# A change to a kernel

A Trainium2 kernel in raw Bass. Each change is traced through the code before it is run; then its result is given, and at the end why.

## The inputs

From the reference program:

~~~python
D_MODEL = 2048
BATCH = 1
SEQ = 256
DEPTH = 2
N_META = 16
HEAD_DIM = 64
SSM_WIDTH = D_MODEL // 2
SSM_GROUP = 16
SSM_GROUPS = SSM_WIDTH // SSM_GROUP
SSM_STATE = 64
FOX_WIDTH = D_MODEL // 4
FOX_HEADS = FOX_WIDTH // HEAD_DIM
DSA_WIDTH = D_MODEL - SSM_WIDTH - FOX_WIDTH
DSA_HEADS = DSA_WIDTH // HEAD_DIM
KV_RANK = D_MODEL // 16
IDX_HEADS = 16
IDX_DIM = 64
TOPK_MAX = 256
ROPE_THETA = 500000.0
ROT_DIM = HEAD_DIM // 4
D_FF = 11 * D_MODEL // 4
CONV_WIDTH = 3
Q_BLOCK = 128
LN_EPS = 1e-5
RMS_EPS = 1e-6
NEG_INF = -1e30
DT_MIN = 0.001
DT_MAX = 0.1
ALPHA = (2.0 * DEPTH) ** 0.25
BETA = (8.0 * DEPTH) ** -0.25
IN_SPLITS = (SSM_WIDTH, FOX_WIDTH, FOX_WIDTH, FOX_WIDTH, FOX_HEADS, DSA_WIDTH, KV_RANK,
             IDX_HEADS * IDX_DIM, IDX_DIM, IDX_HEADS)
IN_WIDTH = sum(IN_SPLITS)
SPLIT_POINTS = tuple(int(s) for s in np.cumsum(IN_SPLITS)[:-1])
GROUP_SPLIT_POINTS = (SSM_WIDTH, SSM_WIDTH + FOX_WIDTH)
kernel_name = 'hybrid_s5_fox_dsa_trunk'
~~~

The reference program's inputs, by name, type and shape:

~~~text
x: float32 [1, 256, 2048]
meta_tokens: float32 [16, 2048]
ln_in_g: float32 [2048]
ln_in_b: float32 [2048]
w_in: float32 [2, 2048, 4312]
ssm_lam_re: float32 [2, 64, 64]
ssm_lam_im: float32 [2, 64, 64]
ssm_log_dt: float32 [2, 64]
ssm_b_re: float32 [2, 64, 64, 16]
ssm_b_im: float32 [2, 64, 64, 16]
ssm_c_re: float32 [2, 64, 16, 64]
ssm_c_im: float32 [2, 64, 16, 64]
ssm_d: float32 [2, 1024]
ssm_glu_w: float32 [2, 1024, 1024]
ssm_glu_b: float32 [2, 1024]
fox_f_bias: float32 [2, 8]
kv_norm_g: float32 [2, 128]
w_kv_up: float32 [2, 128, 1024]
mix_norm_g: float32 [2, 2048]
w_out: float32 [2, 2048, 2048]
ln1_g: float32 [2, 2048]
ln1_b: float32 [2, 2048]
w_up: float32 [2, 2048, 11264]
conv_w: float32 [2, 3, 11264]
conv_b: float32 [2, 11264]
w_down: float32 [2, 5632, 2048]
ln2_g: float32 [2, 2048]
ln2_b: float32 [2, 2048]
~~~

## The kernel

This version passes the check below. Parts that the changes do not touch are left out, as marked.

~~~python
from contextlib import ExitStack
import concourse.bass as bass
import numpy as np
from concourse import mybir
F32 = mybir.dt.float32
F32R = mybir.dt.float32r
ALU = mybir.AluOpType
ACT = mybir.ActivationFunctionType
AX_X = mybir.AxisListType.X
P = 128
D_MODEL, SEQ, N_META, DEPTH = 2048, 256, 16, 2
NT = SEQ + N_META
HEAD = 64
SSM_W, GROUP, STATE = D_MODEL // 2, 16, 64
HEADS = 8
KV_RANK = 128
IDX_HEADS = 16
# ... lines 18 to 22 left out
HALF_PI = 1.5707963
TAKEN = -3e38
SCALE = HEAD ** -0.5
TWO_PI_LOW = 6.283185
ROUND = 12582912.0
DT = D_MODEL // P
FT = D_FF // P
UT = SSM_W // P
ST = SSM_W // GROUP * STATE // P
MASK_T = 96
# ... lines 33 to 35 left out
SLOTS = 4
PHASES = {"in": (15, DT // KB, 1), "glu": (4, UT // KB, 4), "late": (2, DT // KB, 2), "gated": (8, UT // KB, 4),
# ... lines 38 to 56 left out
CH = 4
NJ = NT // CH
PW = CH + 1
# ... lines 60 to 82 left out
def side_bank(kind, n):
    return 2 + SIDE.index((kind, n)) % 2
CHUNKS = DT // 2
# ... lines 86 to 91 stand in the diff
    kind, i = n // (HEADS * NQ), n % (HEADS * NQ)
    return kind, 2 * (i // (2 * NQ)) + i % 2, i % (2 * NQ) // 2
def index_unit(n):
# ... lines 95 to 97 left out
Y_BANKS = (2, 2, 2, 4, 5, 6)
# ... lines 99 to 109 left out
for _name, _cols in (("ident", P), ("ones", P), ("perm", P), ("rope_c", NT), ("rope_s", NT), ("time", NT),
                     ("causal", MASK_T), ("sel", 2 * HEADS), ("later", NT // 2)):
    CONST[_name] = (_at, _cols)
    _at += _cols
# ... lines 114 to 127 stand in the diff
            return ctx.enter_context(nc.semaphore(name))
        base = (nc.sbuf_base + 63) // 64 * 64
        cursor = {"at": base}
        def place(name, shape, dt=F32, at=None):
            size = 4 * int(np.prod(shape[1:]))
            where = cursor["at"] if at is None else at
            t = nc.alloc_sbuf_tensor_at(name, shape, dt, offset=where)
            if at is None:
                cursor["at"] += (size + 31) // 32 * 32
            return t, where + (size + 31) // 32 * 32
# ... lines 138 to 141 left out
        par, _ = place("par", [P, PARAM_COLS])
# ... lines 143 to 153 left out
        w_lo, e = place("w_lo", [P, SLOTS, KB, 2 * P], F32R, at=e)
        w_lo_end = e
        hsum, e2 = place("hsum", [P, 2, NT], at=ffn_end)
        pivot, _ = place("pivot", [P, NT], at=e2)
        assert e <= nc.sbuf_usable_end, (e, nc.sbuf_usable_end)
# ... lines 159 to 166 stand in the diff
        in_lo = [place("in_lo_a", [P, SLOTS // 2, KB, 2 * P], F32R, at=e)[0]]
        yssm, e = place("yssm", [P, UT, NT], at=e)
        gated_w = [place(f"gated_w{b}", [P, KB, 2 * P], F32R, at=a)[0] for b, a in enumerate(
# ... lines 170 to 176 stand in the diff
        mixer_end = e
        sq_out, _ = place("sq_out", [P, DT, NT], at=mixer_end)
        v_tok, e = place("v_tok", [P, 2, NQ, 512], at=mixer_end)
# ... lines 180 to 190 left out
        y_at = (end - DT * NT * 4) // 32 * 32
        assert e <= y_at and w_lo_end <= y_at
        y_hi, e = place("y_hi", [P, DT, NT], F32R, at=y_at)
        b_st, e = place("b_st", [P, UT, 2, 4, GROUP], at=mixer_end)
        c_st, e = place("c_st", [P, UT, 2, 4, GROUP], at=e)
        abp, e = place("abp", [P, CH, 2, 4, 2 * GROUP], at=e)
        cap, e = place("cap", [P, 2, 2, 4, PW, 2 * GROUP], at=e)
        kexp, e = place("kexp", [P, CH, 4, 2 * GROUP], at=e)
# ... lines 199 to 218 stand in the diff
            return cst[0:rows, at:at + (cols or n)]
        def rope_tile(r):
            if r < 9:
                return proj[:, IQ0 + r - 1 if r else IK, :]
# ... lines 223 to 228 stand in the diff
            return first_group((n - 1) // 2, "out" if n % 2 else "down") + g + 3
        def w_low(phase, slot):
            if phase == "in":
# ... lines 232 to 235 left out
        def param(name, at, n=1, rows=P):
            o = PARAM[name][0] + at
            return par[0:rows, o:o + n]
        w_loaded = [sem(f"w_loaded{s}") for s in range(SLOTS)]
        block_used = sem("block_used")
# ... lines 241 to 246 stand in the diff
        first_sum, pivot_made, spread_made, mean_summed = sem("first_sum"), sem("pivot_made"), sem("spread_made"), sem("mean_summed")
        h_summed, sq_summed, scaled = sem("h_summed"), sem("sq_summed"), sem("scaled")
        h_made, xhi_made, xlo_made = sem("h_made"), sem("xhi_made"), sem("xlo_made")
        dt_made, freq_made, trig_made, c_made = (sem(n) for n in ("dt_made", "freq_made", "trig_made", "c_made"))
        turns_made, table_made, abs_made, zeroed = (sem(n) for n in ("turns_made", "table_made", "abs_made", "zeroed"))
        abp_made, abt_mm, abt_made, cap_made, k_mm, kexp_made, skip_made = (sem(n) for n in (
            "abp_made", "abt_mm", "abt_made", "cap_made", "k_mm", "kexp_made", "skip_made"))
        p_made, p_read, s_made, y_mm, y_read = (sem(n) for n in ("p_made", "p_read", "s_made", "y_mm", "y_read"))
        gelu_made, sig_made, glu_made, glu_sq, glu_ms, glu_sd, ymul = (sem(n) for n in (
            "gelu_made", "sig_made", "glu_made", "glu_sq", "glu_ms", "glu_sd", "ymul"))
        glu_summed = sem("glu_summed")
        rot_made, roped = sem("rot_made"), sem("roped")
        ckv_sq, ckv_ms, ckv_sd, ckv_normed, kv_mm, kv_made = (sem(n) for n in (
            "ckv_sq", "ckv_ms", "ckv_sd", "ckv_normed", "kv_mm", "kv_made"))
        f_neg, f_exp, f_ln, cum_made = sem("f_neg"), sem("f_exp"), sem("f_ln"), sem("cum_made")
        vt_made, fox_v_made, dsa_v_made = sem("vt_made"), sem("fox_v_made"), sem("dsa_v_made")
        iwt_made, iw_made = sem("iwt_made"), sem("iw_made")
        idx_mm, idx_relu, idx_used, bias_made = sem("idx_mm"), sem("idx_relu"), sem("idx_used"), sem("bias_made")
        score_made, max_made, prob_made, ptr_made, pt_made, o_made, den_made, o_read = (sem(n) for n in (
            "score_made", "max_made", "prob_made", "ptr_made", "pt_made", "o_made", "den_made", "o_read"))
        ysq, ysd, ynorm, yt_mm, yt_made = (sem(n) for n in ("ysq", "ysd", "ynorm", "yt_mm", "yt_made"))
        yhi_made, ylo_made = sem("yhi_made"), sem("ylo_made")
        cpar_made, conv_a, conv1_made, gate_made = sem("cpar_made"), sem("conv_a"), sem("conv1_made"), sem("gate_made")
        prod_made, ghi_made, g_made = sem("prod_made"), sem("ghi_made"), sem("g_made")
        dve_step = sem("dve_step")
        stored = sem("stored")
        block = ctx.enter_context(nc.Block())
        @block.sync
# ... lines 275 to 283 stand in the diff
                for first, last, free, count in ((mixer, gates, in_lo_made, first_low(l, "in")),
                                                 (gates, ffn, block_used, gates - SLOTS),
                                                 (ffn, end_at, lo_made, first_low(l, "late"))):
                    with sp.Fori(0, (last - first) // SLOTS) as it:
                        for b in range(SLOTS):
                            src = stream[bass.ds(it * SLOTS + (first + b), 1), :, :].rearrange("a p (k m) -> p (a k) m", k=KB)
                            sp.wait_ge(free, it * SLOTS + (count + b + 1))
                            sp.dma_start(raw[:, b, :, :], src).then_inc(w_loaded[b], 16)
            for c in range(4):
                sp.wait_ge(h_made, CHUNKS * 2 * DEPTH + 2 * (c + 1))
                sp.dma_start(out[:, 4 * c:4 * c + 4, :], h[:, 4 * c:4 * c + 4, :]).then_inc(stored, 16)
            sp.wait_ge(stored, 64)
        @block.gpsimd
        def _(pool):
            nc.gpsimd.memset(ones[:, :], 1.0).then_inc(ones_made, 1)
            for l in range(DEPTH):
                if l:
                    pool.wait_ge(mean_made, 2 * l + 1)
                else:
                    pool.wait_ge(par_loaded, 16)
# ... lines 304 to 314 left out
        def _(pe):
            def query_t0(l):
                return LAST_T0[0] if l == DEPTH - 1 else 0
            def products(l, phase, rhs, ready, t0=0, wide=None):
                groups, blocks, body = PHASES[phase]
# ... lines 320 to 388 left out
            def first_norm_sums():
# ... lines 390 to 401 left out
                pe.wait_ge(sq_summed, 1)
# ... lines 403 to 405 left out
            def layer_norm_sums(n):
                last = [(h, DT - 2), (h, DT - 1)]
                folded = [(hsum, 0), (hsum, 1)]
                for i, (part, k) in enumerate(last + folded if n % 2 else folded + last):
                    if k == DT - 2:
                        pe.wait_ge(psum_free, group_done(n, 7))
                    elif k == 0:
# ... lines 413 to 422 stand in the diff
            def decay_transposes(l, m):
                pe.wait_ge(abp_made, l * UT + m + 1)
                if l * UT + m:
                    pe.wait_ge(p_read, l * UT + m)
                for i in range(2 * CH):
                    mm = pe.transpose(ps[:, 4 + i // 4, i % 4 * P:i % 4 * P + P],
                                      abp[:, i // 2, i % 2, :, :].rearrange("p e q -> p (e q)"), const("ident"))
# ... lines 430 to 723 left out
        def _(act):
            def cast(l, phase, n, loop=0):
# ... lines 726 to 728 left out
                if b >= SLOTS:
                    act.wait_ge(block_used, loop + (b - SLOTS + 1))
                act.activation(w_hi[:, slot, :, :], raw[:, slot, :, :], ACT.Copy).then_inc(hi_made, 1)
            def layer_norm(n, gain, shift, following=None):
                if n == 0:
                    for c in range(4):
                        act.wait_ge(centered, c + 1)
                        act.activation(sq_first[:, 4 * c:4 * c + 4, :], h[:, 4 * c:4 * c + 4, :], ACT.Square).then_inc(squared, 1)
# ... lines 737 to 741 left out
                act.activation(rstd[:, :], rstd[:, :], ACT.Sqrt, bias=LN_EPS).then_inc(dev_made, 1)
                if n == 0:
                    act.wait_ge(par_loaded, 16)
                for c in range(CHUNKS):
                    act.wait_ge(scaled, CHUNKS * n + c + 1)
                    for k in range(2 * c, 2 * c + 2):
                        last = act.activation(h[:, k, :], h[:, k, :], ACT.Identity, bias=param(shift[0], shift[1] + k),
                                              scale=param(gain[0], gain[1] + k))
                    last.then_inc(h_made, 1)
# ... lines 751 to 753 left out
                    if following and c in (3, 4, 6, 7):
                        cast(*following, SLOTS + (3, 4, 6, 7).index(c))
            def early_square(n):
                act.wait_ge(centered, 4 + n)
# ... lines 758 to 774 stand in the diff
                    act.wait_ge(block_used, first_block(l, "in") + (n + 1 if n >= WOVEN else 6 if n < 6 else 8))
                    dst, src = proj[:, t, :], ps[:, bank, 0:NT]
                    if t < U0 + UT:
# ... lines 778 to 784 left out
                    act.activation(dst, src, ACT.Copy, scale=SCALE if FQ0 <= t < FQ0 + 4 else 1.0).then_inc(in_read, 1)
                def wave_table(m):
# ... lines 787 to 796 left out
                    act.activation(table[:, 0, :, :], turns[:, 1, :, :], ACT.Sin, bias=HALF_PI, scale=-TWO_PI_LOW).then_inc(table_made, 1)
# ... lines 798 to 801 left out
                def read_kernel(m):
                    act.wait_ge(k_mm, l * UT + m + 1)
                    for e in range(4):
                        rows = slice(32 * e, 32 * e + 32)
                        last = act.activation(kexp[rows, :, e, :], ps[rows, 6, 0:P].rearrange("p (k q) -> p k q", k=CH), ACT.Copy)
# ... lines 807 to 859 left out
                def gate_out(g):
                    if g < 4:
                        act.wait_ge(block_used, first_block(l, "glu") + 2 * (g + 1))
                        for j in range(2):
                            sg = act.activation(yssm[:, 2 * g + j, :], ps[:, 2 * (g % 2) + j, 0:NT], ACT.Sigmoid,
                                                bias=param("glu_b", l * UT + 2 * g + j))
# ... lines 866 to 877 left out
                for i in range(16):
                    for n in range(3 * i, 3 * i + 3):
# ... lines 880 to 883 left out
                        act.activation(relu[0:qn, n % 4, 0:qs + qn], ps[0:qn, 4 + n % 4, 0:qs + qn], ACT.Relu,
                                       scale=SCALE).then_inc(idx_relu, 1)
# ... lines 886 to 901 left out
                def output_deviations(kind):
                    act.wait_ge(ysq, 6 * l + NQ * (kind + 1))
                    for q in range(NQ):
                        n = NQ * kind + q
                        qn = QT[q][1]
                        act.activation(stat[0:qn, 4, n:n + 1], stat[0:qn, 3, n:n + 1], ACT.Sqrt, bias=RMS_EPS,
                                       scale=1.0 / 512).then_inc(ysd, 1)
# ... lines 909 to 915 left out
                for n in range(UNITS + 3):
                    if n < UNITS:
# ... lines 918 to 921 left out
                        act.activation(probs[0:qn, n % 3, 0:qs + qn], ps[0:qn, S_BANKS[n % 3], 0:qs + qn], ACT.Exp,
                                       bias=stat[0:qn, 0, n % 4:n % 4 + 1],
# ... lines 924 to 939 left out
                    if n >= 3:
# ... lines 941 to 945 left out
                        act.activation(y_tok[0:qn, kind, q, hd * HEAD:(hd + 1) * HEAD], ps[0:qn, 7, 0:HEAD], ACT.Copy,
                                       scale=stat[0:qn, 2, m % 4:m % 4 + 1]).then_inc(o_read, 1)
# ... lines 948 to 975 left out
                def convolve(g, odd, i=0):
# ... lines 977 to 986 left out
                    for j in range(2):
                        act.activation(conv[:, odd, j, :], ps[:, 2 * odd + j, 0:NT], ACT.Identity,
                                       bias=cpar[:, odd, j:j + 1], scale=cpar[:, odd, 2 + j:3 + j]).then_inc(conv_a, 1)
# ... lines 990 to 1006 left out
                    cast(l, "down", n)
                convolve(FT - 1, 1)
# ... lines 1009 to 1014 stand in the diff
                        group_square(ln + 1, n // blocks - 1)
                if l + 1 < DEPTH:
                    for n in range(SLOTS):
                        cast(l + 1, "in", n)
                layer_norm(ln + 1, ("ln2_g", l * DT), ("ln2_b", l * DT), (l + 1, "in") if l + 1 < DEPTH else None)
        @block.vector
        def _(dve):
            steps = {"n": 0}
            sums = {}
            def mark(ins):
                steps["n"] += 1
                ins.then_inc(dve_step, 1)
                return steps["n"]
            def after(n=None):
                dve.wait_ge(dve_step, steps["n"] if n is None else n)
            def spread(ap, n):
                return ap.unsqueeze(1).to_broadcast([ap.shape[0], n, ap.shape[1]])
            def low_part(l, phase, n, loop=0):
                b = first_block(l, phase) + n
                slot = b % SLOTS
                dve.wait_ge(hi_made, loop + (first_split(l, phase) + n + 1))
                dve.tensor_tensor(w_low(phase, slot), raw[:, slot, :, :], w_hi[:, slot, :, :].bitcast(F32),
                                  ALU.subtract).then_inc(in_lo_made if phase == "in" else lo_made, 1)
            def first_norm_stats():
# ... lines 1039 to 1051 left out
                dve.tensor_tensor(sq_first[:, 0:2, :], sq_first[:, 0:2, :], sq_first[:, 2:4, :], ALU.add).then_inc(sq_summed, 1)
# ... lines 1053 to 1055 left out
            def center_early(n):
                after()
                dve.wait_ge(psum_free, group_done(n, 2))
                dve.tensor_tensor(h[:, 0:EARLY, :], h[:, 0:EARLY, :], spread(pivot[:, :], EARLY), ALU.add).then_inc(centered, 1)
            def sum_means(n, g):
                h2 = h[:, 2 * g:2 * g + 2, :]
                if g == 3:
                    dve.wait_ge(centered, 4 + n)
                    dve.wait_ge(psum_free, group_done(n, 3))
                    made = dve.tensor_tensor(hsum[:, :, :], h[:, 4:6, :], h2, ALU.add)
                else:
                    dve.wait_ge(psum_free, group_done(n, g))
                    after(sums["mean"])
                    made = dve.tensor_tensor(hsum[:, :, :], hsum[:, :, :], h2, ALU.add)
                if g == 6:
                    made.then_inc(mean_summed, 1)
                else:
                    sums["mean"] = mark(made)
            def fold_squares(n, part):
                sq = squares_of(n)
                dve.wait_ge(squared, squared_by(n, part))
# ... lines 1077 to 1091 stand in the diff
                    for b in range(2):
                        low_part(*low_parts, b)
                elif low_parts and n % 2 == 0:
                    low_part(*low_parts, 0)
                shift, shift_sq = squares_of(n)[:, 4, :], squares_of(n)[:, 5, :]
                dve.wait_ge(sq_summed, n + 1)
# ... lines 1098 to 1101 left out
                def unshift(c, chunks=1):
                    part = h[:, 2 * c:2 * (c + chunks), :]
                    return mark(dve.tensor_tensor(part, part, spread(shift, 2 * chunks), ALU.add))
                def scale(c, shifted):
                    after(shifted)
                    h2 = h[:, 2 * c:2 * c + 2, :]
                    dve.tensor_tensor(h2, h2, spread(rstd[:, :], 2), ALU.mult).then_inc(scaled, 1)
                def low_x(c):
                    dve.wait_ge(xhi_made, CHUNKS * n + c + 1)
                    t = slice(2 * c, 2 * c + 2)
                    dve.tensor_tensor(x_lo[:, t, :], h[:, t, :], x_hi[:, t, :].bitcast(F32), ALU.subtract).then_inc(xlo_made, 1)
                dve.wait_ge(var_made, n + 1)
                after()
                dve.scalar_tensor_tensor(out=rstd[:, :], in0=ps[:, 6, 0:NT], scalar=1.0 / D_MODEL, in1=shift_sq,
                                         op0=ALU.mult, op1=ALU.subtract).then_inc(spread_made, 1)
# ... lines 1117 to 1151 left out
            def residual(l, phase, g):
                blocks = PHASES[phase][1]
# ... lines 1154 to 1177 left out
                sums["before"] = mark(dve.tensor_tensor(h2, h2, spread(pivot[:, :], 2), ALU.add))
# ... lines 1179 to 1219 left out
            def tripled(ap, count, axis):
                shape = list(ap.shape)
                shape.insert(axis, count)
                return ap.unsqueeze(axis).to_broadcast(shape)
            def input_terms(m):
# ... lines 1225 to 1228 left out
                for c in range(2):
                    last = dve.tensor_tensor(two[:, 4 * c:4 * c + 4, :, :], tripled(b_st[:, m, 1 - c, :, :], CH, 2),
                                             tripled(im[:, c, :, :], GROUP, 3), ALU.mult)
                mark(last)
            def input_powers(l, m):
# ... lines 1234 to 1238 left out
                for half in range(2):
                    rows = slice(64 * half, 64 * half + 64)
                    last = dve.tensor_tensor(
# ... lines 1242 to 1244 left out
            def output_terms(l, m):
# ... lines 1246 to 1248 left out
                for c in range(2):
                    last = dve.tensor_tensor(terms[:, 1, 4 * c:4 * c + 4, :, :], tripled(c_st[:, m, 1 - c, :, :], PW, 2),
                                             tripled(a_im[:, m, c, :, :], GROUP, 3), ALU.mult)
                mark(last)
            def output_powers(l, m):
# ... lines 1254 to 1257 left out
                for half in range(2):
                    rows = slice(64 * half, 64 * half + 64)
                    last = dve.tensor_tensor(
                        cap[rows, m % 2, :, :, :, GROUP * half:GROUP * half + GROUP].rearrange("p c e k q -> p (c e) k q"),
                        terms[rows, 0, :, :, :], terms[rows, 1, :, :, :], ALU.add)
                last.then_inc(cap_made, 1)
            def kernel_skip(l, m):
                n = l * UT + m
                dve.wait_ge(kexp_made, n + 1)
                dve.scalar_tensor_tensor(out=kexp[:, 0, :, :], in0=const("ident").rearrange("p (e q) -> p e q", e=4),
                                         scalar=param("d_skip", n), in1=kexp[:, 0, :, :], op0=ALU.mult, op1=ALU.add).then_inc(skip_made, 1)
            t1, t2, z = (rot[:, c, :, :, :] for c in range(3))
            spare = [t1, t2, z, states[:, :, :, :]]
            def turn_sums(l, m):
                n = l * UT + m
                sums = ps[:, 4:8, 0:2 * NJ].rearrange("p e (c j) -> p e c j", c=2)
# ... lines 1274 to 1276 left out
                dve.tensor_tensor(t2[:, :, ::-1, :], sums, table[:, 2:4, :, :].rearrange("p k e j -> p e k j"), ALU.mult).then_inc(p_read, 1)
# ... lines 1278 to 1283 left out
            def turn_back():
                after()
                dve.tensor_tensor(t1, z, tripled(table[:, 0, :, :], 2, 2), ALU.mult)
                mark(dve.tensor_tensor(t2[:, :, ::-1, :], z, table[:, 1:3, :, :].rearrange("p k e j -> p e k j"), ALU.mult))
            def make_states(l, m):
                n = l * UT + m
                if n:
# ... lines 1291 to 1358 stand in the diff
                    mark(dve.tensor_tensor(tmp[2], c_re, zi, ALU.mult))
                    mark(dve.tensor_tensor(tmp[3], c_im, zr, ALU.mult))
                    after()
                    mark(dve.tensor_tensor(c_re, tmp[0], tmp[1], ALU.subtract))
                    mark(dve.scalar_tensor_tensor(out=c_im, in0=tmp[2], scalar=-1.0, in1=tmp[3], op0=ALU.mult, op1=ALU.subtract))
                    after()
                fx, fe = fgate[:, 0, :], fgate[:, 1, :]
                def rope(r):
# ... lines 1367 to 1370 left out
                    dve.tensor_tensor(rope_tile(r), rope_tile(r), side[:, 0, :], ALU.add).then_inc(roped, 1)
                def side_work(step, half):
# ... lines 1373 to 1377 left out
                    if step == MS_STEP and half == 0:
                        dve.wait_ge(in_read, l * TILES_IN + FFIW + 1)
                        dve.tensor_tensor(side[:, 1, :], proj[:, CKV, :], proj[:, CKV, :], ALU.mult).then_inc(ckv_sq, 1)
# ... lines 1381 to 1384 left out
                        dve.scalar_tensor_tensor(out=proj[:, PADT, :], in0=proj[:, CKV, :], scalar=param("kv_g", l), in1=rstd[:, :],
                                                 op0=ALU.mult, op1=ALU.mult).then_inc(ckv_normed, 1)
                    if step == GATE_STEP and half == 0:
                        mark(dve.tensor_scalar(cum[:, :], const("time"), 0.0, None, ALU.mult))
# ... lines 1389 to 1391 left out
                        mark(dve.tensor_scalar(fx, proj[0:8, FFIW, :], param("f_bias", l, rows=8), None, ALU.add))
# ... lines 1393 to 1443 left out
                for q, (qs, qn) in enumerate(QT):
                    last = dve.tensor_scalar(iw_tok[0:qn, q, 0:24], ps[0:qn, 2, 32 * q:32 * q + 24], IDX_HEADS ** -0.5, None,
# ... lines 1446 to 1527 left out
                for n in range(UNITS + 2):
# ... lines 1529 to 1559 left out
                    if GATE_NORM + 4 <= n < GATE_NORM + 8:
                        for k in range(2 * (n - GATE_NORM - 4), 2 * (n - GATE_NORM - 4) + 2):
                            last = dve.scalar_tensor_tensor(out=yssm[:, k, :], in0=yssm[:, k, :], scalar=param("mix_g", l * DT + k),
# ... lines 1563 to 1622 left out
                def convolve(g, odd, i=0):
# ... lines 1624 to 1626 left out
                    for tap in (1, 2):
                        if tap == 2:
                            dve.wait_ge(conv1_made, i * 2 + 2 * n + 2)
                        for j in range(2):
                            last = dve.scalar_tensor_tensor(
# ... lines 1632 to 1634 left out
                            if tap == 1:
                                last.then_inc(conv1_made, 1)
                    last.then_inc(psum_free, 1)
# ... lines 1638 to 1645 left out
                    dve.tensor_tensor(lo, pr_, hi.bitcast(F32), ALU.subtract).then_inc(g_made, 1)
# ... lines 1647 to 1658 left out
                for n in range(4):
                    low_part(l, "down", n)
                convolve(FT - 1, 1)
                blocks = PHASES["down"][1]
                for g in range(8):
# ... lines 1664 to 1669 stand in the diff
                            if g == 3:
                                take_pivot(ln + 1)
                                after()
# ... lines 1673 to 1695 left out
    return np.concatenate([wide, np.stack([a[t, b] for t, b in IN_ORDER[WOVEN:]])], 0)
def constants():
    c = np.zeros((P, CONST_COLS), np.float32)
    def put(name, a):
        at, n = CONST[name]
        c[:a.shape[0], at:at + n] = a
    put("ident", np.eye(P))
    put("ones", np.ones((P, P)))
    rot = HEAD // 4
# ... lines 1705 to 1717 left out
    put("time", np.tile(np.arange(NT) - NT // 2, (P, 1)))
    put("causal", np.where(np.arange(MASK_T)[None, :] <= np.arange(MASK_T)[:, None], 0.0, NEG))
    sel = np.zeros((P, 2 * HEADS))
    put("later", np.tile(np.arange(2 * NJ) % NJ > 0, (P, 1)))
    for part in (slice(r, r + HEADS) for r in (0, 32, 64, 96)):
# ... lines 1723 to 1725 left out
def lay_out(i):
# ... lines 1727 to 1731 left out
        at = np.cumsum([0, 1024, 512, 512, 512, 8, 512, 128, 1024, 64, 16])
# ... lines 1733 to 1742 left out
    params = z((P, PARAM_COLS), np.float32)
    def put(name, a):
        o, n = PARAM[name]
        params[:a.shape[0], o:o + n] = a
    def tiles(a):
        return a.reshape(-1, P).T
    for name, key in (("ln_in_g", "ln_in_g"), ("ln_in_b", "ln_in_b"), ("ln1_g", "ln1_g"), ("ln1_b", "ln1_b"),
                      ("ln2_g", "ln2_g"), ("ln2_b", "ln2_b"), ("mix_g", "mix_norm_g"), ("glu_b", "ssm_glu_b"),
# ... lines 1751 to 1756 stand in the diff
        put(name, i["ssm_" + name].reshape(DEPTH, ST, 2, STATE).transpose(2, 3, 0, 1).reshape(P, -1))
    put("log_dt", np.broadcast_to(i["ssm_log_dt"].reshape(DEPTH, ST, 2, 1), (DEPTH, ST, 2, STATE)
                                  ).transpose(2, 3, 0, 1).reshape(P, -1))
    def states_first(a, axes):
        return np.stack([x.reshape(DEPTH, UT, 4, 2, *x.shape[2:]).transpose(axes) for x in a], 4).reshape(DEPTH, P, UT, 2, 4, GROUP)
# ... lines 1762 to 1776 left out
~~~

## The check

Each version is built for the chip and then run in the instruction-level simulator with its race detector on. The run must end, and the outputs must be finite and agree with the reference within bounds. A version can fail by a data race, a semaphore race, a deadlock, NaN or inf, wrong values, a read of memory that it has not written, or a refusal by the build. The simulator fills memory that was never written with NaN and refuses most reads of bytes that still belong to an earlier tile. The race detector takes semaphore waits and drains, with what follows from them, as order. Queue order serves between TensorE's matmuls and transposes, except in the row-tile case below; on another engine it does not order a compute instruction's write after an earlier compute instruction's read, whatever the distance. It also counts as data races, when nothing orders them, two engines on one PSUM bank and 32-partition quadrant, reads included; two matmuls from different row tiles of one tiling mode into one bank and quadrant; and two Pool instructions in which different Q7 cores both read or both write the same 16 partitions, the cores being counted from each operand's start partition. A wait on an engine's compute instruction covers its earlier compute instructions. Most reads of SBUF or PSUM bytes last written under another tensor's name are refused, padding included.

## Change 1, to the kernel above

~~~diff
--- before.py
+++ after.py
@@ -86,6 +86,8 @@
 PIVOT = 4
 EARLY = 6
 NORM_PARTS = 1 + (DT - EARLY) // 2
+SQ_DOWN = 12
+SQ_PLACE = {3: 6, 4: 8, 5: 10, 6: 2, 7: 6}
 LAST_T0 = (N_META - 2, N_META)
 UNITS = 2 * HEADS * NQ
 def unit(n):
@@ -114,14 +116,14 @@
 CONST_COLS = _at
 PARAM = {}
 _at = 0
-for _name, _cols in (("ln_in_g", DT), ("ln_in_b", DT), ("ln1_g", DEPTH * DT), ("ln1_b", DEPTH * DT),
+for _name, _cols in (("lam_re", DEPTH * ST), ("lam_im", DEPTH * ST), ("log_dt", DEPTH * ST), ("powers", PW), ("ln_in_g", DT), ("ln_in_b", DT), ("ln1_g", DEPTH * DT), ("ln1_b", DEPTH * DT),
                      ("ln2_g", DEPTH * DT), ("ln2_b", DEPTH * DT), ("mix_g", DEPTH * DT),
                      ("conv", DEPTH * FT * 8), ("glu_b", DEPTH * UT),
-                     ("d_skip", DEPTH * UT), ("kv_g", DEPTH), ("f_bias", DEPTH),
-                     ("lam_re", DEPTH * ST), ("lam_im", DEPTH * ST), ("log_dt", DEPTH * ST)):
+                     ("d_skip", DEPTH * UT), ("kv_g", DEPTH), ("f_bias", DEPTH)):
     PARAM[_name] = (_at, _cols)
     _at += _cols
 PARAM_COLS = _at
+DECAY_COLS = PARAM["ln_in_g"][0]
 def hybrid_trunk(nc, x, stream, consts, params, ssm_b, ssm_c, w_kv, out):
     with ExitStack() as ctx:
         def sem(name):
@@ -159,8 +161,10 @@
         end = nc.sbuf_usable_end
         sq_first, e = place("sq_first", [P, DT, NT], at=high)
         first_pivot, _ = place("first_pivot", [P, NT], at=e)
-        sq_down, e = place("sq_down", [P, DT, NT], at=w_lo_end)
-        assert e <= end, (e, end)
+        sq_down, sq_down_end = place("sq_down", [P, SQ_DOWN, NT], at=w_lo_end)
+        small, e = place("small", [P, 20, ST], at=w_lo_end)
+        flat, e = place("flat", [P, 4, ST, PW], at=e)
+        assert e <= sq_down_end <= end, (e, end)
         proj, e = place("proj", [P, 36, NT], at=high)
         kv, e = place("kv", [P, 8, NT], at=e)
         y_lo = [place("gated_lo", [P, UT, NT], F32R, at=e)[0], place("attended_lo", [P, UT, NT], F32R, at=high)[0]]
@@ -170,7 +174,6 @@
             (high + 4 * NT * IQ0, high + 4 * NT * IQ0 + 4 * KB * 2 * P, high + 4 * NT * FV0, e))]
         wkv, e = place("wkv", [P, 1024], at=e)
         cst, e = place("cst", [P, CONST_COLS], at=e)
-        small, e = place("small", [P, 20, ST], at=e)
         ident_r, e = place("ident_r", [P, MASK_T], F32R, at=e)
         causal_r, e = place("causal_r", [P, MASK_T], F32R, at=e)
         sel_r, e = place("sel_r", [P, 2 * HEADS], F32R, at=e)
@@ -199,20 +202,22 @@
         more_lo, e = place("in_lo_b", [P, SLOTS // 2, KB, 2 * P], F32R, at=e)
         in_lo.append(more_lo)
         abt, e = place("abt", [P, CH, 2, P], at=e)
-        a_re, e = place("a_re", [P, UT, 2, 4, PW], at=e)
-        a_im, e = place("a_im", [P, UT, 2, 4, PW], at=e)
-        angle, e = place("angle", [P, ST, PW], at=e)
-        mag, e = place("mag", [P, ST, PW], at=e)
         terms, e = place("terms", [P, 2, 8, PW, GROUP], at=e)
         table, e = place("table", [P, 4, 4, NJ], at=e)
         turns, e = place("turns", [P, 2, 4, NJ], at=e)
         decay, e = place("decay", [P, 4, 2 * NJ], at=e)
         states, e = place("states", [P, 4, 2, NJ], at=e)
         rot, e = place("rot", [P, 3, 4, 2, NJ], at=e)
-        side, e = place("side", [P, 2, NT], at=e)
         fgate, e = place("fgate", [8, 2, NT], at=e)
-        cum, e = place("cum", [P, NT], F32R, at=max(e, y_at + UT * NT * 4))
-        assert y_at + UT * NT * 4 <= e - NT * 4 and e <= end, (e, end)
+        side, e = place("side", [P, 2, NT], at=max(e, y_at + UT * NT * 4))
+        cum, e = place("cum", [P, NT], F32R, at=e)
+        a_re, e = place("a_re", [P, UT, 2, 4, PW], at=max(e, sq_down_end))
+        a_im, e = place("a_im", [P, UT, 2, 4, PW], at=e)
+        angle, e = place("angle", [P, ST, PW], at=e)
+        mag, e = place("mag", [P, ST, PW], at=e)
+        z_re, e = place("z_re", [P, ST], at=e)
+        z_im, e = place("z_im", [P, ST], at=e)
+        assert e <= end, (e, end)
         ps = ctx.enter_context(nc.psum_tensor("ps", [P, 8, 512], F32))
         def const(name, rows=P, cols=None):
             at, n = CONST[name]
@@ -223,6 +228,8 @@
             return kv[:, r - 9, :] if r < 13 else proj[:, DQ0 + r - 13, :]
         def squares_of(n):
             return (sq_down if n % 2 == 0 else sq_out) if n else sq_first
+        def square_at(n, g):
+            return SQ_PLACE[g] if n % 2 == 0 else 2 * g
         def squared_by(n, part):
             return 4 + NORM_PARTS * (n - 1) + part + 1
         def group_done(n, g):
@@ -241,6 +248,7 @@
         hi_made, in_lo_made, lo_made = sem("hi_made"), sem("in_lo_made"), sem("lo_made")
         psum_free, in_read = sem("psum_free"), sem("in_read")
         x_loaded = [sem(f"x_loaded{c}") for c in range(4)]
+        decay_loaded, folded = sem("decay_loaded"), sem("folded")
         par_loaded, mix_loaded, ones_made = sem("par_loaded"), sem("mix_loaded"), sem("ones_made")
         mean_made, centered, squared, var_made, dev_made = (sem(n) for n in (
             "mean_made", "centered", "squared", "var_made", "dev_made"))
@@ -275,9 +283,11 @@
         def _(sp):
             for c in range(4):
                 sp.dma_start(h[:, 4 * c:4 * c + 4, :], x[:, 4 * c:4 * c + 4, :]).then_inc(x_loaded[c], 16)
+                if c == 0:
+                    sp.dma_start(par[:, 0:DECAY_COLS], params[:, 0:DECAY_COLS]).then_inc(decay_loaded, 16)
             for b in range(SLOTS):
                 sp.dma_start(raw[:, b, :, :], stream[b].rearrange("p (k m) -> p k m", k=KB)).then_inc(w_loaded[b], 16)
-            sp.dma_start(par[:, :], params).then_inc(par_loaded, 16)
+            sp.dma_start(par[:, DECAY_COLS:PARAM_COLS], params[:, DECAY_COLS:PARAM_COLS]).then_inc(par_loaded, 16)
             for l in range(DEPTH):
                 mixer, gates, ffn = (first_block(l, p) + SLOTS for p in ("in", "glu", "late"))
                 end_at = min(first_block(l + 1, "in") + SLOTS, DEPTH * BLOCKS_PER_LAYER)
@@ -413,10 +423,11 @@
                         pe.wait_ge(mean_summed, n)
                     mm = pe.matmul(ps[:, 5, 0:NT], ones[:, :], part[:, k, :], start=i == 0, stop=i == 3)
                 mm.then_inc(mean_made, 1)
-                for i, k in enumerate((DT - 2, DT - 1, 0, 1)):
-                    if k == DT - 2:
+                last = square_at(n, 7)
+                for i, k in enumerate((last, last + 1, 0, 1)):
+                    if i == 0:
                         pe.wait_ge(squared, squared_by(n, NORM_PARTS - 1))
-                    elif k == 0:
+                    elif i == 2:
                         pe.wait_ge(sq_summed, n + 1)
                     mm = pe.matmul(ps[:, 6, 0:NT], ones[:, :], squares_of(n)[:, k, :], start=i == 0, stop=i == 3)
                 mm.then_inc(var_made, 1)
@@ -758,17 +769,23 @@
                 act.activation(squares_of(n)[:, 0:EARLY, :], h[:, 0:EARLY, :], ACT.Square).then_inc(squared, 1)
             def group_square(n, g):
                 act.wait_ge(psum_free, group_done(n, g))
-                act.activation(squares_of(n)[:, 2 * g:2 * g + 2, :], h[:, 2 * g:2 * g + 2, :], ACT.Square).then_inc(squared, 1)
+                if n % 2 == 0 and g >= 6:
+                    act.wait_ge(folded, 4 * (n // 2 - 1) + g - 5)
+                at = square_at(n, g)
+                act.activation(squares_of(n)[:, at:at + 2, :], h[:, 2 * g:2 * g + 2, :], ACT.Square).then_inc(squared, 1)
+            def time_steps(l):
+                act.wait_ge(decay_loaded, 16)
+                act.activation(small[:, 0, :], param("log_dt", l * ST, ST), ACT.Exp).then_inc(dt_made, 1)
+            def decay_waves(l):
+                act.wait_ge(freq_made, l + 1)
+                act.activation(mag[:, :, :], flat[:, 0, :, :], ACT.Exp).then_inc(trig_made, 1)
+                act.activation(flat[:, 2, :, :], angle[:, :, :], ACT.Sin, scale=TWO_PI_LOW).then_inc(trig_made, 1)
+                act.activation(flat[:, 3, :, :], flat[:, 1, :, :], ACT.Sin, bias=HALF_PI, scale=-TWO_PI_LOW).then_inc(trig_made, 1)
+            time_steps(0)
+            decay_waves(0)
             layer_norm(0, ("ln_in_g", 0), ("ln_in_b", 0), (0, "in"))
             for l in range(DEPTH):
                 ln = 2 * l + 1
-                act.activation(small[:, 0, :], param("log_dt", l * ST, ST), ACT.Exp).then_inc(dt_made, 1)
-                act.wait_ge(freq_made, l + 1)
-                flat = [t.rearrange("p a b t -> p (a b t)")[:, 0:ST * PW].rearrange("p (s k) -> p s k", k=PW)
-                        for t in (rot[:, 0, :, :, :], rot[:, 1, :, :, :], rot[:, 2, :, :, :], states[:, :, :, :])]
-                act.activation(mag[:, :, :], flat[0], ACT.Exp).then_inc(trig_made, 1)
-                act.activation(flat[2], angle[:, :, :], ACT.Sin, scale=TWO_PI_LOW).then_inc(trig_made, 1)
-                act.activation(flat[3], flat[1], ACT.Sin, bias=HALF_PI, scale=-TWO_PI_LOW).then_inc(trig_made, 1)
                 def read_tile(n):
                     t = IN_ORDER[n][0]
                     bank = t if t < WIDE else t % 2
@@ -1009,6 +1026,10 @@
                 blocks = PHASES["down"][1]
                 for n in range(4, 8 * blocks):
                     cast(l, "down", n)
+                    if l + 1 < DEPTH and n == 6:
+                        time_steps(l + 1)
+                    if l + 1 < DEPTH and n == blocks + 4:
+                        decay_waves(l + 1)
                     if n == 3 * blocks + 10:
                         early_square(ln + 1)
                     if n >= 4 * blocks and n % blocks == 6:
@@ -1077,15 +1098,20 @@
                 if part == 0:
                     mark(dve.tensor_tensor(sq[:, 0:2, :], sq[:, 0:2, :], sq[:, 2:4, :], ALU.add))
                     after()
-                    sums["square"] = mark(dve.tensor_tensor(sq[:, 0:2, :], sq[:, 0:2, :], sq[:, 4:6, :], ALU.add))
+                    made = dve.tensor_tensor(sq[:, 0:2, :], sq[:, 0:2, :], sq[:, 4:6, :], ALU.add)
                 else:
-                    g = part + 2
-                    after(sums["square"])
-                    made = dve.tensor_tensor(sq[:, 0:2, :], sq[:, 0:2, :], sq[:, 2 * g:2 * g + 2, :], ALU.add)
-                    if g == 6:
-                        made.then_inc(sq_summed, 1)
+                    if n % 2 == 0:
+                        dve.wait_ge(folded, 4 * (n // 2 - 1) + part)
                     else:
-                        sums["square"] = mark(made)
+                        after(sums["square"])
+                    at = square_at(n, part + 2)
+                    made = dve.tensor_tensor(sq[:, 0:2, :], sq[:, 0:2, :], sq[:, at:at + 2, :], ALU.add)
+                if part == 4:
+                    made.then_inc(sq_summed, 1)
+                elif n % 2 == 0:
+                    made.then_inc(folded, 1)
+                else:
+                    sums["square"] = mark(made)
             def layer_norm(n, low_parts=None):
                 if n == 0:
                     first_norm_stats()
@@ -1291,68 +1317,74 @@
                     dve.wait_ge(y_mm, n)
                 after()
                 dve.tensor_tensor(states[:, :, :, :], t1, t2, ALU.add).then_inc(s_made, 1)
+            sm = [small[:, c, :] for c in range(20)]
+            s4 = [t.rearrange("p (u e) -> p u e", e=4) for t in sm]
+            def eigenvalues(l):
+                return param("lam_re", l * ST, ST), param("lam_im", l * ST, ST)
+            def decay_angles(l):
+                lr, li = eigenvalues(l)
+                dve.wait_ge(dt_made, l + 1)
+                mark(dve.tensor_tensor(sm[1], lr, sm[0], ALU.mult))
+                mark(dve.tensor_tensor(sm[2], li, sm[0], ALU.mult))
+                after()
+                mark(dve.tensor_scalar(sm[8], sm[2], 1.0 / (2.0 * np.pi), None, ALU.mult))
+                after()
+                mark(dve.tensor_scalar(sm[9], sm[8], ROUND, ROUND, ALU.add, ALU.subtract))
+                after()
+                mark(dve.tensor_tensor(sm[3], sm[8], sm[9], ALU.subtract))
+                after()
+                powers = spread(param("powers", 0, PW), ST)
+                mark(dve.tensor_tensor(angle[:, :, :], tripled(sm[3], PW, 2), powers, ALU.mult))
+                mark(dve.tensor_tensor(flat[:, 0, :, :], tripled(sm[1], PW, 2), powers, ALU.mult))
+                after()
+                mark(dve.tensor_scalar(flat[:, 1, :, :], angle[:, :, :], ROUND, ROUND, ALU.add, ALU.subtract))
+                after()
+                mark(dve.tensor_tensor(angle[:, :, :], angle[:, :, :], flat[:, 1, :, :], ALU.subtract))
+                after()
+                dve.scalar_tensor_tensor(out=flat[:, 1, :, :], in0=angle[:, :, :], scalar=-1.0, in1=angle[:, :, :], op0=ALU.mult,
+                                         op1=ALU.max).then_inc(freq_made, 1)
+            def decay_powers(l):
+                lr, li = eigenvalues(l)
+                mark(dve.tensor_tensor(sm[13], lr, lr, ALU.mult))
+                mark(dve.tensor_tensor(sm[14], li, li, ALU.mult))
+                after()
+                mark(dve.tensor_tensor(sm[13], sm[13], sm[14], ALU.add))
+                after()
+                mark(dve.reciprocal(sm[13], sm[13]))
+                dve.wait_ge(trig_made, 3 * (l + 1))
+                by = [t.rearrange("p (u e) k -> p u e k", e=4) for t in (mag[:, :, :], flat[:, 2, :, :], flat[:, 3, :, :])]
+                for c in range(2):
+                    mark(dve.tensor_tensor(a_re[:, :, c, :, :], by[0], by[2], ALU.mult))
+                mark(dve.tensor_tensor(a_im[:, :, 0, :, :], by[0], by[1], ALU.mult))
+                mark(dve.scalar_tensor_tensor(out=a_im[:, :, 1, :, :], in0=by[0], scalar=-1.0, in1=by[1], op0=ALU.mult, op1=ALU.mult))
+                after()
+                one_re, one_im = a_re[:, :, 0, :, 1], a_im[:, :, 0, :, 1]
+                lr4, li4 = lr.rearrange("p (u e) -> p u e", e=4), li.rearrange("p (u e) -> p u e", e=4)
+                mark(dve.tensor_scalar(s4[10], one_re, 1.0, None, ALU.subtract))
+                mark(dve.tensor_tensor(s4[16], one_im, li4, ALU.mult))
+                mark(dve.tensor_tensor(s4[17], one_im, lr4, ALU.mult))
+                after()
+                mark(dve.tensor_tensor(sm[15], sm[10], lr, ALU.mult))
+                mark(dve.tensor_tensor(sm[18], sm[10], li, ALU.mult))
+                after()
+                mark(dve.tensor_tensor(sm[15], sm[15], sm[16], ALU.add))
+                mark(dve.tensor_tensor(sm[17], sm[17], sm[18], ALU.subtract))
+                after()
+                mark(dve.tensor_tensor(z_re[:, :], sm[15], sm[13], ALU.mult))
+                mark(dve.tensor_tensor(z_im[:, :], sm[17], sm[13], ALU.mult))
             dve.memset(rstd[:, :], 0.0).then_inc(psum_free, 2)
+            decay_angles(0)
             layer_norm(0, (0, "in"))
             dve.wait_ge(par_loaded, 16)
             for l in range(DEPTH):
                 ln = 2 * l + 1
-                sm = [small[:, c, :] for c in range(20)]
-                lr, li = param("lam_re", l * ST, ST), param("lam_im", l * ST, ST)
-                dve.wait_ge(dt_made, l + 1)
-                mark(dve.tensor_tensor(sm[1], lr, sm[0], ALU.mult))
-                mark(dve.tensor_tensor(sm[2], li, sm[0], ALU.mult))
-                after()
-                mark(dve.tensor_scalar(sm[8], sm[2], 1.0 / (2.0 * np.pi), None, ALU.mult))
-                after()
-                mark(dve.tensor_scalar(sm[9], sm[8], ROUND, ROUND, ALU.add, ALU.subtract))
-                after()
-                mark(dve.tensor_tensor(sm[3], sm[8], sm[9], ALU.subtract))
+                low_part(l, "in", 2 * SLOTS)
+                if l == 0:
+                    decay_powers(l)
                 dve.wait_ge(mix_loaded, 64 * (l + 1))
-                after()
-                powers = spread(const("time")[:, NT // 2:NT // 2 + PW], ST)
-                flat = [t.rearrange("p a b t -> p (a b t)")[:, 0:ST * PW].rearrange("p (s k) -> p s k", k=PW) for t in spare]
-                mark(dve.tensor_tensor(angle[:, :, :], tripled(sm[3], PW, 2), powers, ALU.mult))
-                mark(dve.tensor_tensor(flat[0], tripled(sm[1], PW, 2), powers, ALU.mult))
-                after()
-                mark(dve.tensor_scalar(flat[1], angle[:, :, :], ROUND, ROUND, ALU.add, ALU.subtract))
-                after()
-                mark(dve.tensor_tensor(angle[:, :, :], angle[:, :, :], flat[1], ALU.subtract))
-                after()
-                dve.scalar_tensor_tensor(out=flat[1], in0=angle[:, :, :], scalar=-1.0, in1=angle[:, :, :], op0=ALU.mult,
-                                         op1=ALU.max).then_inc(freq_made, 1)
-                mark(dve.tensor_tensor(sm[13], lr, lr, ALU.mult))
-                mark(dve.tensor_tensor(sm[14], li, li, ALU.mult))
-                after()
-                mark(dve.tensor_tensor(sm[13], sm[13], sm[14], ALU.add))
-                after()
-                mark(dve.reciprocal(sm[13], sm[13]))
-                dve.wait_ge(trig_made, 3 * (l + 1))
-                by = [t.rearrange("p (u e) k -> p u e k", e=4) for t in (mag[:, :, :], flat[2], flat[3])]
-                for c in range(2):
-                    mark(dve.tensor_tensor(a_re[:, :, c, :, :], by[0], by[2], ALU.mult))
-                mark(dve.tensor_tensor(a_im[:, :, 0, :, :], by[0], by[1], ALU.mult))
-                mark(dve.scalar_tensor_tensor(out=a_im[:, :, 1, :, :], in0=by[0], scalar=-1.0, in1=by[1], op0=ALU.mult, op1=ALU.mult))
-                after()
-                one_re, one_im = a_re[:, :, 0, :, 1], a_im[:, :, 0, :, 1]
-                s4 = [t.rearrange("p (u e) -> p u e", e=4) for t in sm]
-                lr4, li4 = lr.rearrange("p (u e) -> p u e", e=4), li.rearrange("p (u e) -> p u e", e=4)
-                mark(dve.tensor_scalar(s4[10], one_re, 1.0, None, ALU.subtract))
-                mark(dve.tensor_tensor(s4[16], one_im, li4, ALU.mult))
-                mark(dve.tensor_tensor(s4[17], one_im, lr4, ALU.mult))
-                after()
-                mark(dve.tensor_tensor(sm[15], sm[10], lr, ALU.mult))
-                mark(dve.tensor_tensor(sm[18], sm[10], li, ALU.mult))
-                after()
-                mark(dve.tensor_tensor(sm[15], sm[15], sm[16], ALU.add))
-                mark(dve.tensor_tensor(sm[17], sm[17], sm[18], ALU.subtract))
-                after()
-                mark(dve.tensor_tensor(sm[15], sm[15], sm[13], ALU.mult))
-                mark(dve.tensor_tensor(sm[17], sm[17], sm[13], ALU.mult))
-                low_part(l, "in", 2 * SLOTS)
-                after()
                 def scale_outputs():
                     tmp = [t.rearrange("p a b t -> p (a b t)")[:, 0:ST * GROUP].rearrange("p (u e q) -> p u e q", u=UT, e=4) for t in spare]
-                    zr, zi = (tripled(s4[c], GROUP, 3) for c in (15, 17))
+                    zr, zi = (tripled(z[:, :].rearrange("p (u e) -> p u e", e=4), GROUP, 3) for z in (z_re, z_im))
                     c_re, c_im = c_st[:, :, 0, :, :], c_st[:, :, 1, :, :]
                     mark(dve.tensor_tensor(tmp[0], c_re, zr, ALU.mult))
                     mark(dve.tensor_tensor(tmp[1], c_im, zi, ALU.mult))
@@ -1664,6 +1696,10 @@
                     for n in range(4, blocks + 4):
                         if g * blocks + n < 8 * blocks:
                             low_part(l, "down", g * blocks + n)
+                        if l + 1 < DEPTH and g == 0 and n == 8:
+                            decay_angles(l + 1)
+                        if l + 1 < DEPTH and g == 1 and n == 8:
+                            decay_powers(l + 1)
                         if n == 5 and g >= 4:
                             sum_means(ln + 1, g - 1)
                         if n == 6:
@@ -1751,6 +1787,7 @@
                       ("d_skip", "ssm_d"), ("kv_g", "kv_norm_g")):
         put(name, tiles(i[key]))
     put("f_bias", i["fox_f_bias"].T)
+    put("powers", np.tile(np.arange(PW), (P, 1)))
     taps = np.concatenate([i["conv_b"][:, None], i["conv_w"][:, ::-1]], 1)
     put("conv", taps.reshape(DEPTH, 4, 2, FT, P).transpose(4, 0, 3, 1, 2).reshape(P, -1))
     for name in ("lam_re", "lam_im"):
~~~

### Trace

1. Hunks in order.
- Constants: `SQ_DOWN = 12`, and `SQ_PLACE` maps groups 3..7 to tiles 6, 8, 10, 2, 6.
- `PARAM`: lam_re, lam_im and log_dt move first, `powers` is new, `DECAY_COLS` marks their end.
- Layout: `sq_down` shrinks to 12 tiles. `small` and a new `flat` overlay its start at `w_lo_end`.
- `small` leaves the mixer chain. `side`, `cum`, `a_re`, `a_im`, `angle`, `mag`, `z_re` and `z_im` move to the top.
- `square_at` is new, with semaphores `decay_loaded` and `folded`.
- Sync: the `par` load is split in two.
- TensorE: the sums of squares use `square_at(n, 7)`.
- ScalarE: `group_square` waits on `folded`. `time_steps` and `decay_waves` run before norm 0 and inside layer 0's down phase.
- VectorE: `fold_squares` uses `folded`. `decay_angles` and `decay_powers` are split off and moved, and `low_part(l, "in", 8)` moves up.
- Host: `powers` is filled.

2. Parameter load. `par[:, 0:DECAY_COLS]` and `par[:, DECAY_COLS:PARAM_COLS]` together cover all columns. Who guards the early read? ScalarE waits `decay_loaded, 16`. VectorE's `decay_angles` waits `dt_made`, which ScalarE posts after that wait, so `lam` and `powers` follow. Only this one DMA posts `decay_loaded`, so 16 is its full count. `decay_powers(0)` comes after these too. `put("powers", np.tile(np.arange(PW), (P, 1)))` gives 128 by 5, the declared shape, with the values 0..4 that `time` gave from `NT // 2`. Closed.

3. Bytes. ST = 32, PW = 5. `small` is 20*32*4 = 2560, `flat` 4*32*5*4 = 2560, `sq_down` 12*272*4 = 13056. So `e <= sq_down_end` holds (5120 against 13056). At the top: a_re 1280, a_im 1280, angle 640, mag 640, z 128 + 128, together 4096. If `a_re` starts at `sq_down_end`, the passing assertion `w_lo_end <= y_at` gives at most y_at + 13056 + 4096 = y_at + 17152, and `end` is at least y_at + 17408. If `side` is pinned at y_at + 8704, the sum is 8704 + 2176 + 1088 + 4096 = 16064. If the chain's own end rules, old and new differ by +256 for z, -2560 for `small` and +32 for the `powers` columns in `par`, so the old fit holds. All three cases fit.

4. Do `small` and `flat` collide with anything live in layer 0 before `decay_powers(0)`? They are written before norm 0. Writers until then include the Pool engine's loads and memsets, `sq_first`, and `in_lo` through `low_part`. The lines that fix where `w_lo` starts are left out. For layer 1 the Pool side waits only `mean_made, 2 * l + 1`, while TensorE's `var_made` products and `shift` still read `sq_down` tiles. In the passing kernel `sq_down` therefore had to be clear of the Pool side's targets, which places `w_lo_end` above kexp. `in_lo_b` follows kexp at once. FFN operands of 44 tiles in two parts take 95744 bytes, plus `w_lo` 16384 (with KB = 4), about 112 KB above `high` if they start there. `in_lo_b` ends near 100 KB above it. That is an estimate; the deciding lines are left out, but nothing printed contradicts it. `sq_first` ends at `high` + 17408.

5. Relative to `high`, `mixer_end` falls by 2560, and `sq_out` with it. By the same estimate `sq_out` now runs from about 67.3 KB to 84.7 KB above `high`, farther below `w_lo`. It still starts where the chain ends. No overlap appears.

6. New tile places in `sq_down` for n = 2 and n = 4. `early_square` fills 0..5. Groups 3, 4, 5 fill 6-7, 8-9, 10-11. Group 6 reuses 2-3: is the reader done? ScalarE waits `4 * (n // 2 - 1) + 1`, which is 1 for n = 2 and 5 for n = 4. Part 0's second add posts it, and the first add, which read 2-3, is earlier on VectorE and covered. Group 7 reuses 6-7 after value 2 (6 for n = 4), posted by part 1, which read them. Each even norm posts four times: parts 0..3. Part p waits base + p, so part 4 waits base + 4 and posts `sq_summed`. For n = 4 the base is 4. The counts agree, and `folded` has one producer engine.

7. TensorE for even n reads tiles 6, 7 after the last `squared`, then 0, 1 after `sq_summed`. For odd n it reads 14, 15, 0, 1 as before. `if i == 0` and `elif i == 2` keep the waits. `shift` and `shift_sq` stay in tiles 4, 5, dead after part 0. The local `folded` list in `layer_norm_sums` shadows the semaphore only there, where it is unused; `last` is reused after its loop.

8. Can ScalarE's wait on `folded` deadlock? Group 6 is squared at down block 7*11 + 6 and needs only part 0, whose input is the early square near block 43. Group 7 needs part 1, whose input is group 3's square near block 50. The fold call sites are left out, but nothing printed makes parts 0 or 1 depend on group 6 or 7.

9. Decay work in layer 0's down phase, blocks = 11. ScalarE: `time_steps(1)` after cast 6, `decay_waves(1)` after cast 15. VectorE: angles after low part 8, powers after low part 11 + 8 = 19. `dt_made` reaches 2, `freq_made` 2, `trig_made` 6; waits are 2, 2 and 6. ScalarE reaches block 15 without low part 19, and VectorE can do its angles once ScalarE has passed 8. No cycle. At the start, ScalarE posts `dt_made`, VectorE does the angles, ScalarE does the waves, and then both enter norm 0.

10. Overwriting `small` and `flat` by `sq_down`: `early_square` waits `centered, 4 + n`, posted by `center_early`, which stands after group 2 and opens with `after()`. Every `decay_powers` instruction is marked and earlier, so its reads are covered. Afterwards layer 1 reads only a_re, a_im, angle, mag, z_re and z_im, all from `sq_down_end` up. The second half of `y_hi` shares those bytes but is written after the Fox attention of its own layer; the arrays are rewritten before layer 1 reads them.

11. Hazards inside the decay code. Each dependent pair has an `after()`: `flat[:, 1]` is read by the subtract, then `after()`, then overwritten. `small` and `flat` are read under the names that wrote them. Operands are fp32 in SBUF on all partitions, legal for both engines. The Trainium skill's VectorE page says a same-engine read after a write needs a semaphore. The removed final `after()` guarded z_re and z_im for `scale_outputs`; its call is left out. a_re and a_im are covered by the inner `after()`. If `input_powers` precedes the call, its wait on the running step count covers z; that stays the open risk.

12. `low_part(l, "in", 8)` now precedes `decay_powers(0)`. It waits for cast 8, which needs block 4 used by TensorE; blocks 4..7 and their low parts do not depend on `decay_powers`. No cycle.

13. Weighing: no printed line gives a fault. The riskiest new access is group 7's square into tiles 6-7, closed by `act.wait_ge(folded, 4 * (n // 2 - 1) + g - 5)`. Remaining doubts are the placement of `w_lo_end` against `in_lo_b` and the z read after the dropped `after()`; the first would show as a race or a refused read, the second as a race. The forecast is a pass.

Verdict before the run: it passes the check (chance of passing: 77 in 100).

### Result

The version passed the check. It also gave the right result on a Trainium2 chip.

## Why change 1 passed

A near version failed with a data race:

~~~text
RaceCondition: Single-core race (core 0)
WRITE(side_111) without proper synchronization with prior op READ(y_hi_97) which is PE instruction #2645, but this WRITE is only synchronized with PE instructions through #2634.
Prior Instruction I-3489 :  PE Matmult wait:S[ylo_made]>=2 out=[dt.float32@ps_set:[[4096, 128], [1, 272]]] in=[dt.float32r@y_hi_97_set+1088:[[4352, 128], [1, 272]], dt.float32r@gated_w1_77_set:[[1024, 128], [1, 128]]] start_tensor_calc=False stop_tensor_calc=False tile_size=(128, 128) tile_position=(0, 0) 
[cut]
~~~

From that version to this one:

~~~diff
--- before.py
+++ after.py
@@ -209,8 +209,7 @@
         states, e = place("states", [P, 4, 2, NJ], at=e)
         rot, e = place("rot", [P, 3, 4, 2, NJ], at=e)
-        side, e = place("side", [P, 2, NT], at=e)
         fgate, e = place("fgate", [8, 2, NT], at=e)
-        cum, e = place("cum", [P, NT], F32R, at=max(e, y_at + UT * NT * 4))
-        assert y_at + UT * NT * 4 <= e - NT * 4
+        side, e = place("side", [P, 2, NT], at=max(e, y_at + UT * NT * 4))
+        cum, e = place("cum", [P, NT], F32R, at=e)
         a_re, e = place("a_re", [P, UT, 2, 4, PW], at=max(e, sq_down_end))
         a_im, e = place("a_im", [P, UT, 2, 4, PW], at=e)
~~~

The easiest place to break was `side`. Moving `small` (2560 bytes) and `a_re`, `a_im`, `angle`, `mag` (3840 bytes) out of the chain ahead of it takes away up to 6400 bytes, so `side` can slide down into the first half of `y_hi`, which the gated products read. The near version still had `place("side", [P, 2, NT], at=e)` and failed. Its message names a WRITE of `side_111` against PE #2645, a READ of `y_hi_97` at `+1088` with `gated_w1_77`, with the writer ordered only through #2634. The offset counts elements, as the steps do (4352 = 16 × 272), and 1088 is 4 × 272, so tile 4, inside the 8 tiles (8704 bytes). The writing instruction is not named; it is likely a rope or `ckv_sq` step on VectorE.

The passing line is `at=max(e, y_at + UT * NT * 4)`, which puts `side`, and `cum` after it, past that half. The near version's assertion, `y_at + UT * NT * 4 <= e - NT * 4`, bounds only where `cum` starts, so it never guarded `side`. Before the change the longer chain likely kept `side` clear; part of it is left out. The rule is the check's: bytes shared under two names need an order between reader and writer, here by semaphore waits or drains and what follows from them.

The trace in hindsight. The forecast was right, but by counts and waits rather than by the nearest risk. Step 3 adds the pinned case correctly, 8704 + 2176 + 1088 + 4096 = 16064, yet no step asks why `side` must lie above the first half of `y_hi`; step 10 treats only the second half. Step 6 holds on recount: `folded` waits 1 and 2 for n = 2, 5 and 6 for n = 4, four posts per even norm. Blocks 43, 50, 83, 15 and 19 also recount. Steps 4 and 5 rested on an estimate over left-out placements, and steps 8 and 11 on left-out call sites. The pass settles, for the checker, the doubts about `w_lo_end` against `in_lo_b` and the read of `z_re` and `z_im`.

To carry over. When arrays are taken out of a chained layout, recompute where each later array lands and which overlaid tensor then shares its bytes. Check that any bound or assertion covers the first array that must stay clear, not only the last.
